# A change to a kernel

A Trainium2 kernel in raw Bass. Each change is traced through the code before it is run; then its result is given, and at the end why.

## The inputs

From the reference program:

~~~python
D_MODEL = 1024
BATCH = 1
SEQ = 512
DEPTH = 2
N_A = DEPTH // 2
N_B = DEPTH - N_A
HEAD_DIM = 64
MEM_LEN = 256
N_MEM_HEADS = 4
MEM_WIDTH = N_MEM_HEADS * HEAD_DIM
MIX_WIDTH = D_MODEL - MEM_WIDTH
CONV_CH = MIX_WIDTH
CONV_WIDTH = 31
N_FOX_HEADS = MIX_WIDTH // HEAD_DIM
D_FF = 2816
FFN_CONV_WIDTH = 3
BLOCK_Q = 128
RMS_EPS = 1e-6
LN_EPS = 1e-5
ROPE_THETA = 10000.0
N_SB_HEADS = D_MODEL // (2 * HEAD_DIM)
N_DSA_HEADS = D_MODEL // (2 * HEAD_DIM)
N_IDX_HEADS = 4
IDX_DIM = 64
DSA_TOPK_MAX = 256
N_DIFF_HEADS = D_MODEL // (2 * HEAD_DIM)
DIFF_DIM = HEAD_DIM
D_FF_2 = ((-(-8 * D_MODEL // 3)) + 255) // 256 * 256
SB_W = N_SB_HEADS * HEAD_DIM
DSA_W = N_DSA_HEADS * HEAD_DIM
EVEN_SPLITS = (SB_W, SB_W, SB_W, DSA_W, HEAD_DIM, HEAD_DIM, N_IDX_HEADS * IDX_DIM, IDX_DIM, N_IDX_HEADS)
EVEN_IN = sum(EVEN_SPLITS)
EVEN_OUT = SB_W + DSA_W
DIFF_W = N_DIFF_HEADS * 2 * DIFF_DIM
N_EVEN = (DEPTH + 1) // 2
N_ODD = DEPTH // 2
ALPHA = (2 * DEPTH) ** 0.25
def setup_inputs(seed=0):
    out = dict(first_inputs(seed))
    for name, value in second_inputs(seed + 1).items():
        if name != "x":
            out[name + "_2"] = value
    return out
def setup_inputs(seed=0):
    import zlib
    import numpy as np
    out = dict(_drawn_inputs(seed))
    spreads = {}
    factors = {'b_glu': 3.468,
     'ln_b': 3.742,
     'g_kv': 2.741,
     'g_mem': 8.0,
     'b_mod_2': 4.014,
     'lam_q1_2': 6.522,
     'lam_k1_2': 5.073,
     'lam_q2_2': 4.9,
     'lam_k2_2': 8.0,
     'subln_g_2': 22.841,
     'b_dw_f': 3.641}
    for name, (base, spread) in spreads.items():
        noise = np.random.default_rng([zlib.crc32(name.encode()), seed]).standard_normal(out[name].shape)
        drawn = base * np.exp(spread * noise) if base else spread * noise
        out[name] = jnp.asarray(drawn.astype(out[name].dtype))
    for name, factor in factors.items():
        out[name] = (out[name] * factor).astype(out[name].dtype)
    return out
~~~

## The kernel

This version passes the check below. Parts that the changes do not touch are left out, as marked.

~~~python
import itertools
import math
from contextlib import ExitStack
import concourse.bass as bass
from concourse import mybir
F32 = mybir.dt.float32
F32R = mybir.dt.float32r
B16 = mybir.dt.bfloat16
I32 = mybir.dt.int32
ACT = mybir.ActivationFunctionType
ALU = mybir.AluOpType
AX = mybir.AxisListType
P = 128
# ... lines 14 to 16 left out
QT = SEQ // P
MEM = 256
DH = 64
# ... lines 20 to 26 left out
RING = 6
OUT_BANK = 7
# ... lines 29 to 38 left out
STRIP = 256
# ... lines 40 to 43 left out
MOD_STRIP = 1024
MOD_PARTS = 12
# ... lines 46 to 50 left out
def build(nc, a, out):
    ctx = ExitStack()
    with ctx:
        def sb(name, shape, dt=F32, where=ctx):
# ... lines 55 to 65 left out
        before = sb("before", [P, P])
# ... lines 67 to 81 left out
        probsT = sb("probsT", [P, 2, 2, SEQ])
        small = sb("small", [P, 128])
        eps_rms, eps_ln = small[:, 0:1], small[:, 1:2]
        neg_lam, gate_bias = small[:, 2:3], small[:, 3:4]
# ... lines 86 to 90 left out
        neg_max, row_sum, row_inv = small[:, 16:32], small[:, 32:48], small[:, 48:64]
# ... lines 92 to 113 left out
        row_of, rows = {}, 0
# ... lines 115 to 119 left out
        with ExitStack() as side:
            hH = sb("hH", [P, KD, SEQ], F32R, side)
            hL = sb("hL", [P, KD, SEQ], F32R, side)
# ... lines 123 to 140 left out
        with ExitStack() as main:
            gH = sb("gH", [P, KD, SEQ], F32R, main)
            gL = sb("gL", [P, KD, SEQ], F32R, main)
# ... lines 144 to 160 left out
            gate = sb("gate", [P, SEQ], F32, main)
# ... lines 162 to 171 left out
            chosen = sb("chosen", [P, QT, SEQ], F32, main)
# ... lines 173 to 179 left out
        ps = ctx.enter_context(nc.psum_tensor("ps", [P, 8, SEQ], F32))
# ... lines 181 to 187 left out
        def at(t, k, lo=0, hi=SEQ):
# ... lines 189 to 193 left out
            def __init__(self, name, engine):
                self.sem = ctx.enter_context(nc.semaphore(name))
                self.count = START
                self.engine = engine
                Signal.made.append(self)
# ... lines 199 to 214 left out
        bank_read = [Signal("bank_read%d" % b, "pool") for b in range(RING)]
# ... lines 216 to 219 left out
        scaled, normed, gate_ready = Signal("scaled", "dve"), Signal("normed", "dve"), Signal("gate_ready", "dve")
        heads_taken, rows_in = Signal("heads_taken", "act"), Signal("rows_in", "pe")
        summed, sums_in, turned_heads = Signal("summed", "pe"), Signal("sums_in", "pe"), Signal("turned_heads", "pe")
        logits_in, turned_in, value_in = Signal("logits_in", "pe"), Signal("turned_in", "pe"), Signal("value_in", "pe")
# ... lines 224 to 232 left out
        squares, roots, highs = Signal("squares", "act"), Signal("roots", "act"), Signal("highs", "act")
        swapped, gates = Signal("swapped", "act"), Signal("gates", "act")
        ff_pre, ff_silu, ff_high = Signal("ff_pre", "act"), Signal("ff_silu", "act"), Signal("ff_high", "act")
        staged, exp_in, turned_act = Signal("staged", "act"), Signal("exp_in", "act"), Signal("turned_act", "act")
# ... lines 237 to 241 left out
        parts, lows = Signal("parts", "dve"), Signal("lows", "dve")
# ... lines 243 to 262 left out
            def __init__(self, form, kt, pieces, width, tokens, gain):
                self.n, self.slot, self.part = len(Strip.made), len(Strip.made) % 2, len(Strip.made) % SLOTS
                Strip.made.append(self)
                self.form, self.kt, self.pieces, self.width, self.tokens, self.gain = form, kt, pieces, width, tokens, gain
                Strip.landed[self.slot] += 16 * len(pieces)
                self.all_landed = Strip.landed[self.slot]
                wide = -(-tokens // (2 * P)) if form == "B" else -(-width // P)
                self.tiles = [Tile(self, f) for f in range(wide)]
                self.size = kt * width
# ... lines 272 to 279 left out
            def __init__(self, strip, f):
                self.strip, self.f = strip, f
                self.bank = next(Tile.ring)
                self.slot = len(Tile.made) % 4
                Tile.made.append(self)
                self.done = tile_done.reserve(1) + 1
                self.free = bank_read[self.bank].reserve(1)
                self.read = self.free + 1
# ... lines 288 to 327 left out
            def __init__(self, form, count, kt, pieces, take, width=STRIP, tokens=SEQ, gain=None, order=None):
                self.form, self.kt, self.take = form, kt, take
                self.strips = [Strip(form, kt, pieces(s), width, tokens, gain(s) if gain else None) for s in range(count)]
                for s, st in enumerate(self.strips):
                    st.run, st.s = self, s
                loads.extend(self.strips)
                self.prepare, self.order, self.errands = None, order, no_errands
                take.attach(self)
# ... lines 336 to 413 left out
        def columns(w, lo, n, k0=0, kt=KD):
            return span(w.rearrange("(k p) c -> p k c", p=P)[:, k0:k0 + kt, :], lo, n)
        def plain(w, lo=0, k0=0, kt=KD):
# ... lines 417 to 420 left out
            def __init__(self, signal_high, signal_low, tiles, first=0):
                self.signal_high, self.signal_low, self.first, self.tiles = signal_high, signal_low, first, tiles
                self.high0, self.low0 = signal_high.reserve(tiles), signal_low.reserve(tiles)
# ... lines 424 to 460 left out
            def __init__(self, dst, scale=1.0):
                self.dst, self.scale = dst, scale
# ... lines 463 to 471 left out
            def __init__(self, dst, n=SEQ, first=0, scale=1.0):
                self.dst, self.n, self.first, self.scale = dst, n, first, scale
# ... lines 474 to 478 left out
            def __init__(self, dst, scale=lambda s: 1.0):
                self.dst, self.scale = dst, scale
# ... lines 481 to 484 left out
        class TakeValues(Take):
            def __init__(self, dst):
                self.dst = dst
# ... lines 488 to 491 left out
            def scalar_tile(self, act, tile):
                if tile.f == 0:
                    to, values = self.halves(tile)
                    act.wait_ge(tile_done.sem, tile.done)
                    act.activation(to, values, ACT.Copy).then_inc(bank_read[tile.bank].sem, 1)
            def vector_tile(self, dve, tile):
                if tile.f == 1:
                    to, values = self.halves(tile)
# ... lines 500 to 502 left out
            def __init__(self, dst, root):
                self.dst, self.root = dst, root
# ... lines 505 to 514 left out
            def __init__(self, layer):
                self.layer = layer
# ... lines 517 to 523 left out
            def __init__(self, dst, scale=lambda f: 1.0):
                self.dst, self.scale = dst, scale
# ... lines 526 to 576 left out
        class TakeResidual(Take):
            def __init__(self, gain=None, then=None, norm=None, aside=None, step0=0):
                self.gain, self.then, self.norm, self.aside, self.step0 = gain, then, norm, aside, step0
# ... lines 580 to 602 left out
            def vector_take(self, dve, s, st):
# ... lines 604 to 615 left out
                first, second = st.tiles
# ... lines 617 to 636 left out
                if self.then == "split":
                    for tile in st.tiles:
                        k = 2 * s + tile.f
                        x, mine = xT[:, k, :], hH[:, k, :].bitcast(F32)
# ... lines 641 to 646 left out
        class TakeGlu(Take):
# ... lines 648 to 650 left out
            def scalar_take(self, act, s, st):
                value, gate_in = st.tiles
# ... lines 653 to 656 left out
            def vector_take(self, dve, s, st):
                value, gate_in = st.tiles
# ... lines 659 to 687 left out
        class TakeFF(Take):
            def __init__(self, first, conv=None):
                self.first, self.conv = first, conv
# ... lines 691 to 769 left out
            def vector_plain(self, dve):
                for s, st in self.numbered():
                    gate_in, value = st.tiles
# ... lines 773 to 780 left out
            def __init__(self, first=0, tiles=KD):
                self.first, self.tiles = first, tiles
                self.gate = Gate(highs, lows, tiles, first)
# ... lines 784 to 795 left out
        def spread_quarters(pe, bank, src, row=0):
# ... lines 797 to 809 left out
            def __init__(self, take, columns=False):
                self.take, self.gate, self.columns = take, take.gate, columns
                self.summed0, self.root0 = summed.reserve(2 if columns else 1), roots.reserve(2 if columns else 1)
                self.inverted0 = inverted.reserve(1)
# ... lines 814 to 834 left out
        class NormParts(Parts):
# ... lines 836 to 846 left out
            def tensor(self, pe):
# ... lines 848 to 853 left out
                if self.bname:
                    for tile in last:
                        pe.wait_ge(bank_read[tile.bank].sem, tile.read)
# ... lines 857 to 871 left out
            def scalar(self, act):
                act.wait_ge(summed.sem, self.summed0 + 1)
                if self.bname:
                    act.activation(quarter_mean, ps[:, 6, 0:P], ACT.Copy).then_inc(means.sem, 1)
# ... lines 876 to 880 left out
                for k in range(KD):
                    act.wait_ge(parts.sem, self.part0 + k + 1)
                    if self.modulated:
                        to_shift = shift_col[:, k:k + 1] if self.bname else mod[:, self.shift + k:self.shift + k + 1]
                        to_scale = mod_plus[:, self.scale + k:self.scale + k + 1]
                        act.activation(hH[:, k, :], xT[:, k, :], ACT.Identity, bias=to_shift, scale=to_scale).then_inc(highs.sem, 1)
                        act.wait_ge(lows.sem, self.gate.low0 + k - 3)
                        act.activation(tmpA[:, k % 4, :], xT[:, k, :], ACT.Identity, bias=to_shift, scale=to_scale).then_inc(plains.sem, 1)
                    else:
                        act.activation(xT[:, k, :], xT[:, k, :], ACT.Identity, bias=col(self.bname, self.k0 + k)
                                       ).then_inc(highs.sem, 1)
# ... lines 892 to 900 left out
            def low(self, dve, k):
                if self.modulated:
                    dve.wait_ge(plains.sem, self.plain0 + k + 1)
                    dve.tensor_tensor(hL[:, k, :], tmpA[:, k % 4, :], hH[:, k, :].bitcast(F32), ALU.subtract).then_inc(lows.sem, 1)
            def vector(self, dve):
                if self.bname:
# ... lines 907 to 918 left out
                    dve.reciprocal(quarter_std, quarter_var).then_inc(inverted.sem, 1)
                    dve.wait_ge(spread_out.sem, self.spread0 + 1)
                    self.centre(dve, 0)
                else:
                    dve.wait_ge(roots.sem, self.root0 + 1)
                    dve.reciprocal(quarter_inv, quarter_std).then_inc(inverted.sem, 1)
# ... lines 925 to 937 left out
        class Stage:
            apart = True
            def __init__(self):
                stages.append(self)
# ... lines 942 to 948 left out
            def __init__(self, prepare, *made, source=None, apart=False):
                super().__init__()
                self.prepare, self.runs, self.apart = prepare, made, apart
                self.sourceH, self.sourceL = source or (hH, hL)
                if isinstance(prepare, LateRoot):
                    made[0].prepare = prepare
# ... lines 955 to 966 left out
        class FeedForward(Stage):
            apart = False
# ... lines 969 to 1001 left out
        class Pair:
            def __init__(self, q, k, values, out, ready, keys=SEQ, masked=True, row=None, blend=False, folded=False):
                self.folded = folded
                self.q, self.k, self.values, self.out, self.ready = q, k, values, out, ready
                self.keys, self.masked, self.row, self.blend = keys, masked, row, blend
                self.heads = 1 if blend else 2
        class PairGate:
            def __init__(self, pairs):
                self.order = [p.out for p in pairs]
                self.high0, self.low0 = highs.reserve(len(pairs)), lows.reserve(len(pairs))
            def high(self, pe, k):
                if k in self.order:
                    pe.wait_ge(highs.sem, self.high0 + self.order.index(k) + 1)
            def low(self, pe, k):
                if k in self.order:
                    pe.wait_ge(lows.sem, self.low0 + self.order.index(k) + 1)
        class Gates(Parts):
            def __init__(self, *gates):
                self.gates, self.gate = gates, self
            def high(self, pe, k):
                for g in self.gates:
                    g.high(pe, k)
            def low(self, pe, k):
# ... lines 1025 to 1037 stand in the diff
                self.gate = PairGate(pairs) if norm is None else norm.attach(pairs)
                self.taken0 = heads_taken.reserve(len(pairs)) if norm else 0
                self.before = [(bank_read[b], bank_read[b].count) for first in sets for b in (first, first + 1) if b < RING]
                self.plan(pace)
            def plan(self, pace):
                tiles = [t for run in self.fill for st in run.strips for t in st.tiles]
# ... lines 1044 to 1048 left out
                upto = pace or self.slots
                for s in range(self.slots):
# ... lines 1051 to 1053 left out
                self.copies, self.takes = [[] for _ in range(self.slots + 3)], [[] for _ in range(self.slots + 3)]
                done = 0
                for s in range(self.slots):
                    done += self.steps[s]
                    for t, end in zip(tiles, ends):
                        if done - self.steps[s] < end <= done:
                            self.copies[s + 1].append(t)
                            self.takes[s + t.strip.run.take.lag].append(t)
            def seen(self, t):
# ... lines 1063 to 1079 stand in the diff
                    lo = hh * DH
                    mm = pe.matmul(ps[:, bank + hh, 0:seen], pair.q[lo:lo + DH, qt * P:qt * P + P], pair.k[lo:lo + DH, 0:seen],
                                   start=True, stop=True)
                    if not pair.masked or pair.folded:
                        mm.then_inc(logits_in.sem, 1)
                if pair.masked and not pair.folded:
                    for hh in range(2):
                        pe.matmul(ps[:, bank + hh, seen - P:seen], ident16[:, :], causal16[:, :], start=False, stop=True,
                                  skip_group_check=True).then_inc(logits_in.sem, 1)
            def turn(self, pe, t):
                n, pair, qt = self.units[t]
                pe.wait_ge(scaled.sem, self.scaled0 + t + 1)
                for hh in range(pair.heads):
                    for k in range(self.seen(t) // P):
                        mm = pe.transpose(ps[:, self.bank(t) + hh, k * P:k * P + P], self.prob(t, hh)[:, k * P:k * P + P], ident[:, :])
                mm.then_inc(turned_in.sem, 1)
            def value(self, pe, t):
                n, pair, qt = self.units[t]
# ... lines 1098 to 1113 stand in the diff
                for run in self.fill:
                    for st in run.strips:
                        for tile in st.tiles:
                            yield from run.tile_steps(pe, tile, *self.source)
            def tensor(self, pe):
                for signal, count in self.before:
                    pe.wait_ge(signal.sem, count)
                fill, units = self.filling(pe), len(self.units)
                for s in range(self.slots):
                    half = -(-self.steps[s] // 2)
                    if s < units:
# ... lines 1125 to 1147 stand in the diff
                        for hh in range(2):
                            c = self.mine(s) + hh
                            act.wait_ge(max_in.sem, self.max0 + 2 * s + hh + 1)
# ... lines 1151 to 1162 stand in the diff
                            split_high(act, tile.strip.n + 2)
                    if self.norm:
                        self.norm.scalar_slot(act, s)
                    if self.beside:
# ... lines 1167 to 1172 stand in the diff
                    if s < units:
                        n, pair, qt = self.units[s]
                        seen, bank = self.seen(s), self.bank(s)
                        for hh in range(2):
                            c = self.mine(s) + hh
                            m = neg_max[:, c:c + 1]
                            dve.wait_ge(logits_in.sem, self.logits0 + 2 * s + hh + 1)
                            if pair.row is None:
                                dve.tensor_reduce(m, ps[:, bank + hh, 0:seen], AX.X, ALU.max, negate=True).then_inc(max_in.sem, 1)
                            else:
# ... lines 1183 to 1209 stand in the diff
                        self.beside.vector_slot(dve, s)
                if self.beside:
                    self.beside.vector_rest(dve)
# ... lines 1213 to 1226 stand in the diff
                self.norm = norm
            def high(self, pe, k):
                if k == 0:
                    pe.wait_ge(normed.sem, self.norm.normed0 + HeadNorm.FIRST)
                if k == 1:
                    self.norm.mean(pe, 1)
# ... lines 1233 to 1235 left out
        class HeadNorm:
            FIRST = 6
            def attach(self, pairs):
                n = len(pairs)
# ... lines 1240 to 1242 left out
                self.heads = [range(0, self.FIRST), range(self.FIRST, n)]
# ... lines 1244 to 1247 left out
            def bank(self, n):
                return 2 * (n % 2) if n < self.FIRST else 13 - n
            def quarters(self, batch):
                return (acc, accq)[batch][:, 0:P]
            def mean(self, pe, batch):
                if batch == 0:
                    for signal, count in self.free:
                        pe.wait_ge(signal.sem, count)
                heads = self.heads[batch]
# ... lines 1257 to 1272 left out
            def take_scalar(self, act, n):
                act.activation(difQ[:, n, :], ps[:, OUT_BANK, :], ACT.Copy).then_inc(heads_taken.sem, 1)
# ... lines 1275 to 1281 left out
            def high(self, act, n):
                act.wait_ge(normed.sem, self.normed0 + n + 1)
                act.activation(gH[:, n, :], difK[:, n, :], ACT.Copy).then_inc(highs.sem, 1)
# ... lines 1285 to 1299 left out
            def invert(self, dve, batch):
                dve.wait_ge(roots.sem, self.root0 + batch + 1)
                dve.reciprocal(self.quarters(batch), self.quarters(batch)).then_inc(inverted.sem, 1)
# ... lines 1303 to 1307 left out
            def low(self, dve, n):
                dve.wait_ge(highs.sem, self.gate.high0 + n + 1)
                dve.tensor_tensor(gL[:, n, :], difK[:, n, :], gH[:, n, :].bitcast(F32), ALU.subtract).then_inc(lows.sem, 1)
# ... lines 1311 to 1329 left out
        class GateRows:
            def __init__(self, forget, mixed, first):
                self.forget, self.mixed, self.first = forget, mixed, first
            def load(self, pool):
# ... lines 1334 to 1336 left out
                for p in range(FOX // 2):
                    if p >= 2:
                        pool.wait_ge(max_in.sem, self.mixed.max0 + 8 * (self.first + p - 1))
                    for hh in range(2):
                        h = 2 * p + hh
                        pool.dma_start(gate_rows[:, p % 2, hh, :], gate_kept[h].partition_broadcast(P)).then_inc(rows_landed[p % 2], 16)
        class Tokens:
            def __init__(self, tiles, arrived, first):
                self.tiles, self.arrived, self.first = tiles, arrived, first
                self.root0, self.normed0 = roots.reserve(len(tiles)), normed.reserve(len(tiles))
# ... lines 1347 to 1353 left out
            def scale(self, dve):
                for t, (src, to) in enumerate(self.tiles):
                    c = self.first + t
                    dve.wait_ge(roots.sem, self.root0 + t + 1)
                    dve.reciprocal(tok_inv[:, c:c + 1], tok_std[:, c:c + 1])
                    dve.drain()
                    dve.tensor_scalar(to, src, tok_inv[:, c:c + 1], None, ALU.mult).then_inc(normed.sem, 1)
        class TokenGate:
            def __init__(self, tokens):
                self.tokens = tokens
                self.turned0 = turned_heads.reserve(KD)
                self.high0, self.low0 = highs.reserve(KD), lows.reserve(KD)
            def turn(self, pe, k):
                if k == 0:
                    pe.wait_ge(normed.sem, self.tokens.normed0 + QT)
                if k >= 2:
                    pe.wait_ge(lows.sem, self.low0 + k - 1)
                for t, (src, to) in enumerate(self.tokens.tiles):
                    last = pe.transpose(ps[:, 6 + k % 2, t * P:t * P + P], to[:, k * P:k * P + P], ident[:, :])
                last.then_inc(turned_heads.sem, 1)
            def high(self, pe, k):
# ... lines 1375 to 1378 left out
                pe.wait_ge(highs.sem, self.high0 + k + 1)
            def low(self, pe, k):
                pe.wait_ge(lows.sem, self.low0 + k + 1)
            def take_high(self, act, k):
                act.wait_ge(turned_heads.sem, self.turned0 + k + 1)
                act.activation(hH[:, k, :], ps[:, 6 + k % 2, :], ACT.Copy, scale=col("g_mix", k)).then_inc(highs.sem, 1)
            def take_low(self, dve, k):
                dve.wait_ge(highs.sem, self.high0 + k + 1)
                dve.scalar_tensor_tensor(hL[:, k, :], ps[:, 6 + k % 2, :], col("g_mix", k), hH[:, k, :].bitcast(F32), ALU.mult, ALU.subtract
                                         ).then_inc(lows.sem, 1)
        class RawTurn:
            def __init__(self):
                self.turned0, self.taken0 = turned_heads.reserve(KD), heads_taken.reserve(KD)
                self.turned = self.turned0 + KD
# ... lines 1393 to 1399 left out
            def take(self, act, k):
                act.wait_ge(turned_heads.sem, self.turned0 + k + 1)
                act.activation(xT[:, k, :], ps[:, 6 + k % 2, :], ACT.Copy).then_inc(heads_taken.sem, 1)
        class MemTurn:
            def __init__(self, tokens, raw_turn):
                self.tokens, self.raw_turn = tokens, raw_turn
                self.turned0 = turned_heads.reserve(KD // 2)
                self.high0, self.low0 = highs.reserve(KD // 2), lows.reserve(KD // 2)
            def steps(self, pe):
                pe.wait_ge(normed.sem, self.tokens.normed0 + 2)
                pe.wait_ge(heads_taken.sem, self.raw_turn.taken0 + KD)
                for i in range(KD // 2):
                    pe.wait_ge(lows.sem, self.low0 + i - 1)
# ... lines 1413 to 1418 left out
            def take_high(self, act, i):
                act.wait_ge(turned_heads.sem, self.turned0 + i + 1)
# ... lines 1421 to 1430 left out
        class Modulation:
# ... lines 1432 to 1434 left out
            def __init__(self):
                self.summed0 = mod_summed.reserve(MOD_PARTS)
                self.formed0, self.turned0 = mod_formed.reserve(4 * MOD_PARTS), mod_turned.reserve(MOD_PARTS)
                self.rows0, self.taken0 = mod_rowed.reserve(MOD_PARTS), mod_taken.reserve(MOD_PARTS)
            def load(self, pool, first, parts):
                for n in range(first * KD, (first + parts) * KD):
# ... lines 1441 to 1443 left out
                    layer, lo = p // (MOD_PARTS // 2), p % (MOD_PARTS // 2) * MOD_STRIP
# ... lines 1445 to 1469 left out
            def turn(self, pe, p):
                pe.wait_ge(mod_rowed.sem, self.rows0 + p + 1)
                for c in range(self.TURNS):
                    last = pe.transpose(ps[:, self.BANK, c * P:c * P + P], mod_rows[:, c * P:c * P + P], ident[:, :])
                last.then_inc(mod_turned.sem, 1)
# ... lines 1475 to 1489 left out
            def __init__(self, modulation, first, parts):
                self.modulation, self.first, self.parts = modulation, first, parts
                self.adds, self.forms, self.turns, self.settles, self.biases = {}, {}, {}, {}, set()
# ... lines 1493 to 1550 left out
            def bank(self, j):
                return 7 - (j - self.BY_PE[0]) % 2
# ... lines 1553 to 1602 left out
            def __init__(self, conv):
                self.conv, self.gate = conv, Gate(highs, lows, NCONV)
                self.free = [(bank_read[b], bank_read[b].count) for b in range(2)]
                self.sums0, self.square0, self.summed0 = sums_in.reserve(1), squares.reserve(NCONV + 1), summed.reserve(NCONV)
                self.root0, self.part0 = roots.reserve(1), parts.reserve(NCONV)
                self.mean0, self.spread0, self.inverted0 = means.reserve(1), spread_out.reserve(2), inverted.reserve(1)
                self.plain0 = plains.reserve(NCONV)
# ... lines 1610 to 1671 left out
            def __init__(self, norm, pairs):
                self.norm, self.pairs, self.gate = norm, pairs, self
# ... lines 1674 to 1822 left out
            def __init__(self):
                self.ready0, self.made0 = angles_in.reserve(1), tables_made.reserve(1)
# ... lines 1825 to 1874 left out
        class Choose:
# ... lines 1876 to 1885 left out
            def tensor(self, pe, st):
                i = self.order[st.n]
                if i == 2:
# ... lines 1889 to 1893 left out
                    for n in (1, 2):
                        pe.wait_ge(rotated.sem, self.sparse.turned0 + n + 1)
                for n in self.scored_in.get(i, ()):
                    h, qt = self.units[n]
# ... lines 1898 to 1900 left out
                    lo, seen = h % 2 * DH, (qt + 1) * P
                    pe.matmul(ps[:, 6 + n % 2, 0:seen], ixQ[lo:lo + DH, h // 2, qt * P:qt * P + P], spK[lo:lo + DH, 1, 0:seen],
                              start=True, stop=True).then_inc(index_in.sem, 1)
            def scalar(self, act, st):
# ... lines 1905 to 1913 left out
                for n in self.scored_in.get(i, ()):
                    h, qt = self.units[n]
                    seen = (qt + 1) * P
                    act.wait_ge(index_in.sem, self.index0 + n + 1)
                    act.wait_ge(scored.sem, self.used0 + n - 3)
                    act.activation(angle[:, n % 4, 0:seen], ps[:, 6 + n % 2, 0:seen], ACT.Relu, scale=SCALE).then_inc(relus.sem, 1)
            def vector(self, dve, st):
# ... lines 1921 to 1924 left out
                for n in self.scored_in.get(i, ()):
                    h, qt = self.units[n]
                    seen = (qt + 1) * P
                    dve.wait_ge(relus.sem, self.relu0 + n + 1)
                    weight, to = spV[:, qt, DH + h:DH + h + 1], chosen[:, qt, 0:seen]
                    if h == 0:
                        dve.tensor_scalar(to, angle[:, n % 4, 0:seen], weight, None, ALU.mult).then_inc(scored.sem, 1)
                    else:
                        dve.scalar_tensor_tensor(to, angle[:, n % 4, 0:seen], weight, to, ALU.mult, ALU.add).then_inc(scored.sem, 1)
                    if qt == QT - 1:
                        dve.drain()
                if i == 3:
                    for qt in range(1, QT):
                        mine = chosen[:, qt, qt * P:qt * P + P]
                        dve.tensor_tensor(mine, mine, causal[:, :], ALU.add)
                    dve.drain()
                for _ in range(self.rounds_in.get(i, 0)):
                    self.round(dve)
            def round(self, dve):
                for qt in range(1, QT):
                    dve.max(top8[:, qt - 1, :], chosen[:, qt, 0:(qt + 1) * P])
                dve.drain()
                for qt in range(1, QT):
                    t = chosen[:, qt, 0:(qt + 1) * P]
                    dve.match_replace(t, top8[:, qt - 1, :], t, TAKEN)
                dve.drain()
            def rounds(self, dve, count):
                for _ in range(min(count, self.rounds_left)):
                    self.round(dve)
                self.rounds_left -= min(count, self.rounds_left)
            def finish(self, dve):
                for qt in range(1, QT):
                    t = chosen[:, qt, 0:(qt + 1) * P]
                    dve.tensor_scalar(t, t, LOWEST, MASKED, ALU.is_gt, ALU.mult)
        class Stick(Stage):
            apart = False
            FIRST = {0: 0, 1: 512, 3: 896, 2: 1024}
            PAIRS = 4
            def __init__(self, choose, runs):
                super().__init__()
                self.choose, self.runs = choose, runs
                self.free = {b: (bank_read[b], bank_read[b].count) for b in range(RING)}
                n = 2 * self.PAIRS
                self.z0, self.keep0, self.suffix0 = stick_z.reserve(n), stick_keep.reserve(n), stick_suffix.reserve(n)
                self.sum0, self.wt0, self.pv0 = stick_sum.reserve(2 * n), stick_wt.reserve(2 * n), stick_pv.reserve(self.PAIRS)
                self.gate = Gate(highs, lows, self.PAIRS)
            def z(self, h):
                return ps[:, 3 * h:3 * h + 3, :].rearrange("p b n -> p (b n)")
            def bank(self, i):
                return 7 - i % 2
# ... lines 1975 to 1978 left out
            def logits(self, pe, i):
# ... lines 1980 to 1982 left out
                for k, f in self.FIRST.items():
# ... lines 1984 to 1989 left out
                    for h in range(2):
                        lo = h * DH
# ... lines 1992 to 1997 left out
            def sums(self, pe, i, h):
                z, kept, later = self.z(h), keep[:, h, :], suffix[:, h, :]
# ... lines 2000 to 2006 left out
                add(z[:, 2 * P:4 * P], neg_ones, later[:, 0:2 * P]).then_inc(stick_sum.sem, 1)
# ... lines 2008 to 2011 left out
                add(z[:, one + 2 * P:one + 3 * P], neg_ones, later[:, 2 * P:3 * P]).then_inc(stick_sum.sem, 1)
            def values(self, pe, i):
                pe.wait_ge(stick_wt.sem, self.wt0 + 4 * i + 3)
                if i == 0:
                    self.taken(pe, self.runs[2])
                    pe.wait_ge(relus.sem, self.choose.relu0 + len(self.choose.units))
                if i >= 2:
                    pe.wait_ge(lows.sem, self.gate.low0 + i - 1)
                for k in range(QT):
# ... lines 2021 to 2023 left out
                    for h in range(2):
                        lo = i * P + h * DH
# ... lines 2026 to 2036 left out
            def take_high(self, act, i):
                act.wait_ge(stick_pv.sem, self.pv0 + i + 1)
                act.activation(gH[:, i, :], ps[:, self.bank(i), :], ACT.Copy).then_inc(highs.sem, 1)
            def scalar(self, act):
                fetch_table(act, ACT.Softplus)
                for i in range(self.PAIRS):
# ... lines 2043 to 2048 left out
                    for h in range(2):
                        for part, (lo, hi) in enumerate(((0, SEQ), (SEQ, 1280))):
                            act.wait_ge(stick_sum.sem, self.sum0 + 4 * i + 2 * h + part + 1)
                            act.activation(stick_w[:, h, lo:hi], self.z(h)[:, lo:hi], ACT.Exp).then_inc(stick_wt.sem, 1)
# ... lines 2053 to 2055 left out
            def add_later(self, dve, i, h):
                kept, later = keep[:, h, :], suffix[:, h, :]
# ... lines 2058 to 2064 left out
            def take_low(self, dve, i):
                dve.wait_ge(highs.sem, self.gate.high0 + i + 1)
                dve.tensor_tensor(gL[:, i, :], ps[:, self.bank(i), :], gH[:, i, :].bitcast(F32), ALU.subtract).then_inc(lows.sem, 1)
# ... lines 2068 to 2077 left out
        class Output(Stage):
            apart = False
            def __init__(self, norm):
                super().__init__()
                self.norm = norm
                self.turn0, self.act0, self.dve0 = turned_heads.reserve(KD), turned_act.reserve(QT), turned_dve.reserve(QT)
            def tensor(self, pe):
                self.norm.tensor(pe)
                for n in range(KD):
                    h, t = n // QT, n % QT
                    if n >= 4:
                        pe.wait_ge(turned_act.sem, self.act0 + (n - 3) // 2)
# ... lines 2090 to 2095 left out
            def scalar(self, act):
                self.norm.scalar(act)
                for n in range(1, KD, 2):
                    h, t = n // QT, n % QT
                    act.wait_ge(turned_heads.sem, self.turn0 + n + 1)
                    act.activation(tok_out[:, t, h * 512:h * 512 + 512], ps[:, n % 4, :], ACT.Copy).then_inc(turned_act.sem, 1)
# ... lines 2102 to 2107 left out
            def store(self, sp):
                for n in range(KD):
                    h, t = n // QT, n % QT
                    if n % 2:
                        sp.wait_ge(turned_act.sem, self.act0 + n // 2 + 1)
# ... lines 2113 to 2134 left out
        opening.norm = ConvNorm(opening.conv)
        mem_mixed.before.append((conv_begun, opening.conv.begun0 + NCONV))
        heads = (gH, gL)
# ... lines 2138 to 2161 left out
        rest = Run("A", 5, KD, lambda s: strip_of(w_b if order[s][0] == "q" else w, order[s][1] * STRIP),
# ... lines 2163 to 2165 left out
        def fox_row(p):
            def row(dve, hh, qt):
                if hh == 0 and qt == 0:
                    dve.wait_ge(rows_landed[p % 2], 32 * (p // 2 + 1))
                return gate_rows[:, p % 2, hh, :]
            return row
        def fox_pair(p):
            key = made(ahead, 1, p % 2) if p < 2 else made(rest, 2 * (p // 2) - 1, p % 2)
            return Pair(foxQ[:, p, :], foxK[:, p, :], lambda k, hh: foxV[:, k, p * P + hh * DH:p * P + hh * DH + DH], p,
                        both(made(rest, 2 * (p // 2), p % 2), key), row=fox_row(p))
        def fox_values_ready(pe):
            for st in fox_values.strips:
# ... lines 2178 to 2184 stand in the diff
        Products(Gates(mixed.gate), Run("A", 4, KD, plain(a["w_out"][1]), residual), source=heads)
        last = TakeResidual(then="squares")
        conv_ff(1, residual, last)
        def modulate(l, chunk):
            return 48 * l + KD * chunk
        def gated_ff(l, residual, last):
# ... lines 2191 to 2206 left out
        for run in even_runs:
            run.errands = choose
        stick = Stick(choose, stick_runs)
        def sparse_pair(p):
            return Pair(spQ[:, p, :], spK[:, 0, :], lambda k, hh: spV[:, k, 0:DH], 4 + p,
                        both(made(sparse_q, p // 2, p % 2), sparse_run.take.keys_ready), row="chosen", folded=True)
# ... lines 2213 to 2219 stand in the diff
        gated_ff(0, residual, last)
        w_o = a["w_in_odd_2"][0]
        def strip_pairs(first):
            return lambda s: pairs_of(w_o, 0, w_o, D)(first + s)
        def dif_take(first):
            return TakeRope(lambda s, f: (difK if f else difQ)[:, first + s, :], lambda f: 1.0 if f else SCALE)
# ... lines 2226 to 2229 left out
        rest = Run("A", 6, KD, strip_pairs(2), dif_take(2))
        def dif_row(p):
            def row(dve, hh, qt):
                if p == hh == qt == 0:
# ... lines 2234 to 2246 left out
        mixed = Mixed([dif_pair(p) for p in range(8)], (3, 5), (rest,), pace=24, values_ready=dif_values_ready, norm=HeadNorm())
# ... lines 2248 to 2275 left out
        def _(pool):
# ... lines 2277 to 2308 left out
            pool.wait_ge(value_in.sem, fox_mixed.value0 + len(fox_mixed.units))
            pool.wait_ge(max_in.sem, fox_mixed.max0 + 2 * len(fox_mixed.units))
# ... lines 2311 to 2362 left out
~~~

## The check

Each version is built for the chip and then run in the instruction-level simulator with its race detector on. The run must end, and the outputs must be finite and agree with the reference within bounds. A version can fail by a data race, a semaphore race, a deadlock, NaN or inf, wrong values, a read of memory that it has not written, or a refusal by the build. The simulator fills memory that was never written with NaN and refuses most reads of bytes that still belong to an earlier tile.

## Change 1, to the kernel above

~~~diff
--- before.py
+++ after.py
@@ -1025,13 +1025,20 @@
                 for g in self.gates:
                     g.low(pe, k)
         class Mixed(Stage):
-            def __init__(self, pairs, sets, fill=(), pace=None, values_ready=None, apart=False, source=(hH, hL), norm=None, beside=None):
+            def __init__(self, pairs, sets, fill=(), pace=None, values_ready=None, apart=False, source=(hH, hL), norm=None, beside=None,
+                         deep=None, deep_sets=None, outs=None, first_use=()):
                 super().__init__()
                 self.pairs, self.sets, self.fill, self.apart, self.source = pairs, sets, fill, apart, source
                 self.values_ready, self.norm, self.beside = values_ready, norm, beside
                 self.units = [(n, pair, qt) for n, pair in enumerate(pairs) for qt in range(QT)]
                 n = len(self.units)
-                self.slots = n + 3
+                self.deep, self.outs, self.first_use = n if deep is None else deep, outs or [OUT_BANK] * len(pairs), dict(first_use)
+                self.banks = [(sets if t < self.deep else deep_sets)[t % len(sets if t < self.deep else deep_sets)] for t in range(n)]
+                self.buffers = list(sets) + [b for b in deep_sets or () if b not in sets]
+                lags = [1 if t >= self.deep else 0 for t in range(n)]
+                self.slots = n + 3 + lags[-1]
+                self.scaled_at, self.turned_at, self.valued_at, self.taken_at = [[[t for t in range(n) if t + later + lags[t] == s]
+                                                                                  for s in range(self.slots + 2)] for later in (0, 1, 2, 3)]
                 self.logits0, self.max0, self.exp0 = logits_in.reserve(2 * n), max_in.reserve(2 * n), exp_in.reserve(2 * n)
                 self.scaled0, self.turned0, self.tact0 = scaled.reserve(n), turned_in.reserve(n), turned_act.reserve(n)
                 self.value0 = value_in.reserve(n)
@@ -1063,17 +1070,23 @@
                 n, pair, qt = self.units[t]
                 return (qt + 1) * P if pair.masked else pair.keys
             def bank(self, t):
-                return self.sets[t % len(self.sets)]
+                return self.banks[t]
+            def out(self, n):
+                return ps[:, self.outs[n], :]
             def prob(self, t, hh):
-                u = t % len(self.sets)
+                u = self.buffers.index(self.banks[t])
                 return tmpB[:, 2 * u + hh, :] if u < 2 else tmpA[:, hh, :]
             def mine(self, t):
                 return 2 * (t % 8)
             def logits(self, pe, t):
                 n, pair, qt = self.units[t]
                 seen, bank = self.seen(t), self.bank(t)
-                if t >= len(self.sets):
-                    pe.wait_ge(turned_act.sem, self.tact0 + t - len(self.sets) + 1)
+                used = [e for e in range(t) if self.banks[e] == bank]
+                if used:
+                    pe.wait_ge(turned_act.sem, self.tact0 + used[-1] + 1)
+                else:
+                    for signal, count in self.first_use.get(bank, ()):
+                        pe.wait_ge(signal.sem, count)
                 if qt == 0:
                     pair.ready(pe)
                 for hh in range(2):
@@ -1098,16 +1111,20 @@
                 pe.wait_ge(turned_act.sem, self.tact0 + t + 1)
                 if t == 0 and self.values_ready:
                     self.values_ready(pe)
-                if qt == 0 and n:
-                    if self.norm is None:
-                        pe.wait_ge(lows.sem, self.gate.low0 + n)
+                if qt == 0:
+                    used = [e for e in range(n) if self.outs[e] == self.outs[n]]
+                    if not used:
+                        for signal, count in self.first_use.get(self.outs[n], ()):
+                            pe.wait_ge(signal.sem, count)
+                    elif self.norm is None:
+                        pe.wait_ge(lows.sem, self.gate.low0 + used[-1] + 1)
                     else:
                         pe.wait_ge(heads_taken.sem, self.taken0 + n)
                 blocks = self.seen(t) // P
                 for k in range(blocks):
                     for hh in range(pair.heads):
                         lo, rows = (0, P) if pair.blend else (hh * DH, DH)
-                        mm = pe.matmul(ps[lo:lo + rows, OUT_BANK, qt * P:qt * P + P], pair.values(k, hh),
+                        mm = pe.matmul(self.out(n)[lo:lo + rows, qt * P:qt * P + P], pair.values(k, hh),
                                        probsT[:, t % 2, hh, k * P:k * P + P], start=(k == 0), stop=(k == blocks - 1))
                 mm.then_inc(value_in.sem, 1)
             def filling(self, pe):
@@ -1125,23 +1142,34 @@
                         self.logits(pe, s)
                     for _ in range(half):
                         next(fill)
-                    if 1 <= s <= units:
-                        self.turn(pe, s - 1)
-                    if 2 <= s <= units + 1:
-                        self.value(pe, s - 2)
+                    for t in self.turned_at[s]:
+                        self.turn(pe, t)
+                    for t in self.valued_at[s]:
+                        self.value(pe, t)
                     for _ in range(self.steps[s] - half):
                         next(fill)
                     if self.norm:
                         self.norm.tensor_slot(pe, s)
                     if self.beside:
                         self.beside.tensor_slot(pe, s)
+                if self.norm is None and self.outs[-2] != OUT_BANK:
+                    pe.wait_ge(lows.sem, self.gate.low0 + len(self.pairs) - 1)
                 if self.beside:
                     self.beside.tensor_rest(pe)
+            def copy_turned(self, act, t):
+                heads, seen, bank = self.units[t][1].heads, self.seen(t), self.bank(t)
+                act.wait_ge(turned_in.sem, self.turned0 + t + 1)
+                act.wait_ge(value_in.sem, self.value0 + t - 1)
+                act.activation(probsT[:, t % 2, 0:heads, 0:seen], ps[:, bank:bank + heads, 0:seen], ACT.Copy).then_inc(turned_act.sem, 1)
             def scalar(self, act):
                 units = len(self.units)
                 for s in range(self.slots + 1):
-                    if 3 <= s <= units + 2 and self.units[s - 3][2] == QT - 1:
-                        self.take_scalar(act, self.units[s - 3][0])
+                    for t in self.taken_at[s]:
+                        if self.units[t][2] == QT - 1:
+                            self.take_scalar(act, self.units[t][0])
+                    for t in self.turned_at[s]:
+                        if t >= self.deep:
+                            self.copy_turned(act, t)
                     if s < units:
                         n, pair, qt = self.units[s]
                         seen, bank = self.seen(s), self.bank(s)
@@ -1151,12 +1179,9 @@
                             to = self.prob(s, hh)[:, 0:seen]
                             act.activation(to, ps[:, bank + hh, 0:seen] if pair.row is None else to, ACT.Exp, bias=neg_max[:, c:c + 1],
                                            scale=1.0 if pair.row is None else -1.0, accum_out=row_sum[:, c:c + 1]).then_inc(exp_in.sem, 1)
-                    if 1 <= s <= units:
-                        t = s - 1
-                        heads, seen, bank = self.units[t][1].heads, self.seen(t), self.bank(t)
-                        act.wait_ge(turned_in.sem, self.turned0 + t + 1)
-                        act.wait_ge(value_in.sem, self.value0 + t - 1)
-                        act.activation(probsT[:, t % 2, 0:heads, 0:seen], ps[:, bank:bank + heads, 0:seen], ACT.Copy).then_inc(turned_act.sem, 1)
+                    for t in self.turned_at[s]:
+                        if t < self.deep:
+                            self.copy_turned(act, t)
                     for tile in self.copies[s]:
                         tile.strip.run.take.scalar_tile(act, tile)
                         if tile is tile.strip.tiles[-1]:
@@ -1167,6 +1192,22 @@
                         self.beside.scalar_slot(act, s)
                 if self.beside:
                     self.beside.scalar_rest(act)
+            def scale(self, dve, t):
+                n, pair, qt = self.units[t]
+                seen = self.seen(t)
+                c = self.mine(t)
+                first, second = self.prob(t, 0)[:, 0:seen], self.prob(t, 1)[:, 0:seen]
+                inv = row_inv[:, c:c + 2]
+                dve.wait_ge(exp_in.sem, self.exp0 + 2 * t + 2)
+                dve.reciprocal(inv, row_sum[:, c:c + 2])
+                dve.drain()
+                if pair.blend:
+                    dve.tensor_scalar(second, second, inv[:, 1:2], neg_lam, ALU.mult, ALU.mult)
+                    dve.drain()
+                    dve.scalar_tensor_tensor(first, first, inv[:, 0:1], second, ALU.mult, ALU.add).then_inc(scaled.sem, 1)
+                else:
+                    dve.tensor_scalar(first, first, inv[:, 0:1], None, ALU.mult)
+                    dve.tensor_scalar(second, second, inv[:, 1:2], None, ALU.mult).then_inc(scaled.sem, 1)
             def vector(self, dve):
                 units = len(self.units)
                 for s in range(self.slots + 1):
@@ -1183,27 +1224,16 @@
                                 row = chosen[:, qt, 0:seen] if pair.row == "chosen" else pair.row(dve, hh, qt)[:, 0:seen]
                                 dve.tensor_tensor_reduce(out=self.prob(s, hh)[:, 0:seen], in0=ps[:, bank + hh, 0:seen], in1=row, scale=-1.0,
                                                          scalar=-LOWEST, op0=ALU.add, op1=ALU.min, accum_out=m).then_inc(max_in.sem, 1)
-                    if 3 <= s <= units + 2 and self.units[s - 3][2] == QT - 1:
-                        self.take_vector(dve, self.units[s - 3][0])
+                    for t in self.taken_at[s]:
+                        if self.units[t][2] == QT - 1:
+                            self.take_vector(dve, self.units[t][0])
                     for tile in self.takes[s]:
                         tile.strip.run.take.vector_tile(dve, tile)
                     for tile in self.copies[s - 1] if s else ():
                         if tile is tile.strip.tiles[-1]:
                             split_low(dve, tile.strip.n + 2)
-                    if s < units:
-                        c = self.mine(s)
-                        first, second = self.prob(s, 0)[:, 0:seen], self.prob(s, 1)[:, 0:seen]
-                        inv = row_inv[:, c:c + 2]
-                        dve.wait_ge(exp_in.sem, self.exp0 + 2 * s + 2)
-                        dve.reciprocal(inv, row_sum[:, c:c + 2])
-                        dve.drain()
-                        if pair.blend:
-                            dve.tensor_scalar(second, second, inv[:, 1:2], neg_lam, ALU.mult, ALU.mult)
-                            dve.drain()
-                            dve.scalar_tensor_tensor(first, first, inv[:, 0:1], second, ALU.mult, ALU.add).then_inc(scaled.sem, 1)
-                        else:
-                            dve.tensor_scalar(first, first, inv[:, 0:1], None, ALU.mult)
-                            dve.tensor_scalar(second, second, inv[:, 1:2], None, ALU.mult).then_inc(scaled.sem, 1)
+                    for t in self.scaled_at[s]:
+                        self.scale(dve, t)
                     if self.norm:
                         self.norm.vector_slot(dve, s)
                     if self.beside:
@@ -1213,14 +1243,14 @@
             def take_scalar(self, act, n):
                 act.wait_ge(value_in.sem, self.value0 + QT * n + QT)
                 if self.norm is None:
-                    act.activation(gH[:, self.pairs[n].out, :], ps[:, OUT_BANK, :], ACT.Copy).then_inc(highs.sem, 1)
+                    act.activation(gH[:, self.pairs[n].out, :], self.out(n), ACT.Copy).then_inc(highs.sem, 1)
                 else:
                     self.norm.take_scalar(act, n)
             def take_vector(self, dve, n):
                 if self.norm is None:
                     k = self.pairs[n].out
                     dve.wait_ge(highs.sem, self.gate.high0 + n + 1)
-                    dve.tensor_tensor(gL[:, k, :], ps[:, OUT_BANK, :], gH[:, k, :].bitcast(F32), ALU.subtract).then_inc(lows.sem, 1)
+                    dve.tensor_tensor(gL[:, k, :], self.out(n), gH[:, k, :].bitcast(F32), ALU.subtract).then_inc(lows.sem, 1)
         class NormGate(PairGate):
             def __init__(self, norm, pairs):
                 super().__init__(pairs)
@@ -2178,7 +2208,9 @@
                 for tile in st.tiles:
                     fox_values.take.ready(pe, tile)
         mixed = Mixed([mem_pair(q_mem1[:, p, :], 1, p, 6 + p, made(ahead, 0, p)) for p in range(2)] + [fox_pair(p) for p in range(6)],
-                      (3, 5), (rest,), pace=22, values_ready=fox_values_ready)
+                      (3, 5), (rest,), pace=22, values_ready=fox_values_ready, deep=24, deep_sets=(0, 3, 5),
+                      outs=[OUT_BANK] * 6 + [2, OUT_BANK], first_use={b: [(bank_read[e], bank_read[e].count) for e in late]
+                                                                     for b, late in ((0, (0, 1)), (2, (2,)))})
         rows, fox_mixed = GateRows(forget.take, mixed, 2), mixed
         use_banks(*range(RING))
         residual = TakeResidual(then="split", norm=("g_ffn", KD))
@@ -2213,7 +2245,8 @@
         def sparse_values_ready(pe):
             pe.wait_ge(sparse_values.sem, choose.values0 + 1)
             pe.wait_ge(lows.sem, stick.gate.low0 + 3)
-        mixed = Mixed([sparse_pair(p) for p in range(4)], (1, 3, 5), values_ready=sparse_values_ready)
+        mixed = Mixed([sparse_pair(p) for p in range(4)], (1, 3, 5), values_ready=sparse_values_ready, deep=0, deep_sets=(1, 3, 5),
+                      outs=[0, OUT_BANK, 0, OUT_BANK], first_use={5: [(lows, stick.gate.low0 + stick.PAIRS)]})
         mixed.before.append((stick_wt, stick.wt0 + 4 * stick.PAIRS))
         residual, last = TakeResidual(modulate(0, 2), "sums"), TakeResidual(modulate(0, 5), "sums")
         Products(Gates(stick.gate, mixed.gate), Run("A", 4, KD, plain(a["w_out_even_2"][0]), residual), source=heads)
~~~

### Trace

1. The diff, hunk by hunk.
 - `__init__`: new arguments `deep, deep_sets, outs, first_use`; a bank per unit in `self.banks`; prob buffers keyed by bank; lag lists `scaled_at` to `taken_at`; `self.slots` grows by `lags[-1]`.
 - `bank`, `out`, `prob`, `logits`: per-unit bank, per-pair output bank, waits by last user of the bank.
 - `value`: output-bank wait by last user; the matmul writes `self.out(n)`.
 - `tensor`: turn and value by list; a closing wait on `lows`.
 - `scalar`: `copy_turned` before the exp for deep units, after it otherwise.
 - `vector`: `scale` moved out and driven by `scaled_at`.
 - `take_scalar`, `take_vector`: read `self.out(n)`.
 - Fox call: deep from 24, banks (0,3,5), pair 6 out to bank 2. Sparse call: deep 0, outs 0,7,0,7, `first_use` on bank 5.

2. Default calls (difference attention and the opening memory stage). `deep` is n, so lags are 0 and `slots` is n+3 as before. `used[-1]` equals t - len(sets), the old wait. `taken_at[s]` holds s-3, matching the old guard. With a norm, n=0 finds `used` empty and no `first_use`; n>0 waits `heads_taken` as before. `self.outs[-2]` is reached only without a norm and needs two pairs; the constructor of `mem_mixed` is left out, but four memory heads make two pairs. Same order as before.

3. Fox units. Eight pairs, 32 units, slots 36. Units 0-23 alternate banks 3 and 5. Units 24-31 take 0,3,5,0,3,5,0,3. Each unit holds bank and bank+1, so the sets are {0,1}, {3,4}, {5,6}; outputs use 7 and, for pair 6, 2. No overlap inside the stage.

4. Does the changeover reuse a bank early? Unit 25 on bank 3 waits `turned_act` for unit 22, unit 26 on bank 5 for unit 23, unit 27 on bank 0 for unit 24. The prob buffers follow: `buffers` is [3,5,0], so bank 0 maps to `tmpA[:, hh]`. The wait on the copy also covers the PE reads of the buffer, as `copy_turned` waits `turned_in`. Reuse is ordered.

5. First use of bank 0 at unit 24: the wait covers `bank_read[0]` and `bank_read[1]` at counts taken in the call's arguments, after `rest` was built, and tiles reserve at construction. Bank 2 is likewise waited at unit 24's value (n=6). Could the wait lock up? With pace 22 the fill ends at slot 21; ACT copies run at `s + 1` = 22. DVE takes run at 21 + `lag`. DVE at slot 24 waits first for logits(24), so a bank release by DVE with lag 3 would deadlock; lag 2 lands at 23. The lag and the take of `rest` are left out. Pair 6's own `ready` was already required at slot 24, for tile f=0 of the last strips. No printed line shows a cycle.

6. Does someone else hold `tmpA` at slot 24? The printed users are `NormParts`, in another stage. The fill's take is left out. Nothing printed conflicts.

7. Slot walk over the changeover. Unit 23: scaled 23, turned 24, valued 25, taken 26. Unit 24: scaled 25, turned 26, valued 27, taken 28. ACT slot 24 runs exp(24), then copies 23; slot 25 copies nothing; slot 26 copies 24, then exp(26). Logits(26) needs copy 23, from ACT slot 24. Logits(27) needs copy 24, from ACT slot 26, which needs turn(24) in PE slot 26. All point backwards.

8. Outputs of fox. Pairs 1-5 wait `low0 + n`, as before. Pair 6 uses bank 2 with its `first_use`. Pair 7 finds `used[-1]` = 5 and waits `low0 + 6`. After the stage the ring is 0-5, so bank 2 could be overwritten by the residual products while ACT and DVE still read pair 6. The closing line waits `low0 + 7`, and a low itself waits for its high. Banks 0,1 and 3-5: each value waits `turned_act`, the final read of the logits banks. The reuse is covered.

9. Sparse steady state: 16 units, all lag 1, slots 20. At slot s PE runs logits(s), turn(s-2), value(s-3); ACT runs take(s-4), copy(s-2), exp(s); DVE runs max(s), take(s-4), scale(s-1). Logits(s) waits copy s-3 (ACT slot s-1). Turn(s-2) waits scale s-2 (DVE slot s-1). Copy(s-2) waits turn(s-2), in PE slot s, and value s-4, in PE slot s-1. Take(s-4) waits value s-4. The last unit, 15, is taken at slot 19, within `range(self.slots + 1)`. No cycle.

10. `probsT` has two slots. `copy_turned(t)` waits `value0 + t - 1`, hence value t-2, the previous reader of slot t%2. The statistics columns repeat every 8 units, while scale runs one slot late; exp(t+8) follows turn(t+6) through the copy, so scale(t) is long done.

11. Sparse entry. Stick's z holds banks 0-5 and its outputs 7,6,7,6. The stage starts after `stick_wt` reaches `stick.wt0 + 16`, so the final exponentials have read z. Bank 0, a new output bank with no `first_use`, is therefore free. Logits(2) writes banks 5 and 6. In the old order, turn(0) in slot 1 waited on DVE work queued behind stick's `take_low(3)`; the lag moves that turn after logits(2). The new `first_use` waits four stick lows, covering bank 6. Bank 7 is first written by pair 1 at unit 4; before it, `sparse_values_ready` at unit 0 waits three lows, so the i=2 reader of bank 7 is done.

12. Sparse outputs: pair 2 waits pair 0's low, pair 3 waits pair 1's. Pair 0's low is taken at slot 7 and pair 2's value begins at slot 11, so no lock. The closing wait `low0 + 3` frees bank 0 for `w_out_even_2`.

13. `scale` itself: same operands, drains between reciprocal and its reader and between the blend steps; `neg_lam` still a per-partition scalar. The drain follows the Trainium skill's vector page, which says a same-engine read-after-write of a [P,1] scalar is stale without separation. PSUM reads stay on ACT and DVE, matmul output stays in one bank.

14. Weighing. No printed line gives a fault. The riskiest new access is pair 6's output in bank 2 ahead of the residual ring, closed by the `lows` wait in `tensor`; next is logits(2) on bank 6, closed by the sparse `first_use`. Residual doubt sits in the hidden lag and `tmpA` use of the fox fill. The forecast is a pass.

Verdict before the run: it passes the check (chance of passing: 80 in 100).

### Result

The version failed with a data race.

~~~text
RaceCondition: Single-core race (core 0)
READ(chosen) without proper synchronization with prior op WRITE(chosen) which is DVE instruction #1437, but this READ is only synchronized with DVE instructions through #1436.
Prior Instruction I-19885 : DVE TensorScalarPtr out=[dt.float32@chosen_set+512:[[2048, 128], [1, 256]]] in=[dt.float32@chosen_set+512:[[2048, 128], [1, 256]], -300000000000000000000000000000000000000, -1267650600228229400000000000000] op0=AluOpType.is_gt reverse0=False op1=AluOpType.mult reverse1=False apply_transpose=False is_tensor_scalar_addr=False is_scalar_tensor_tensor=False is_tensor_tensor_scan=False negate_second_output=False 
Current Instruction I-19895 : DVE TENSOR_TENSOR_REDUCE_ADD_MIN wait:S[logits_in]>=99 out=[dt.float32@tmpB_set+1024:[[2048, 128], [1, 256]], dt.float32@small_set+18:[[128, 128], [1, 1]]] in=[dt.float32@ps_set+1536:[[4096, 128], [1, 256]], dt.float32@chosen_set+512:[[2048, 128], [1, 256]], 300000000000000000000000000000000000000, -1] isa_opcode=174 verify=True op_name=TENSOR_TENSOR_REDUCE_ADD_MIN rd1_en=True subdim=0 shape=CustomDveShape.TTSS imm2=0.0 row=2 perf_max=0 stateful=False 
~~~

## Trying a fix

The message names DVE write #1437, the `is_gt`/`mult` of `Choose.finish` on `chosen` at offset 512, width 256: `qt` 1. The reader also runs on DVE. Its `ps_set+1536` is bank 3 and `small_set+18` is `neg_max` column 2, so it is the max of sparse unit 1, `hh` 0. `finish` ends without a drain. Before the change, slot 0 ran max(0), on `qt` 0 only, then `scale` work with `dve.drain()`, so slot 1 read drained data. `deep=0` gives unit 0 lag 1, so `scaled_at` moves that work to slot 1, behind max(1). `logits_in` orders PE, not the DVE write. The repair must complete all three writes before slot 1. A drain at the end of `finish` does so and keeps the lag; units 2 and 3 read the other two writes.

~~~diff
--- before.py
+++ after.py
@@ -1987,4 +1987,5 @@
                     t = chosen[:, qt, 0:(qt + 1) * P]
                     dve.tensor_scalar(t, t, LOWEST, MASKED, ALU.is_gt, ALU.mult)
+                dve.drain()
         class Stick(Stage):
             apart = False
~~~

The new drain stands after the `qt` 1 to 3 writes and before any sparse max, whatever slot `scale` takes. It waits only for earlier DVE work, so it adds no semaphore count and no cycle. The same lost drain could expose another hazard in slot 1, likely only in left-out stick code that touches `tmpB`. The run had reached the sparse stage, so the fox changeover probably holds; the later banks, outputs and closing wait were traced as ordered. A pass is likely. Chance of passing: 86 in 100.

The patched version passed the check.

The pass confirms the cure: the order `scaled_at` took away now comes from `finish`; nothing was run on a chip. "The repair must complete all three writes before slot 1" is too strong: slot 1 reads only the `qt` 1 write, and `scale(0)`'s drain precedes slot 2. The lag stays. The call of `finish` is left out; the message shows its `qt` 1 write ahead of unit 1's max, but that the drain stands before any sparse max, as the try says, is not printed. If the call precedes the stage, a drain before `Mixed.vector`'s loop should serve too.

## Why change 1 failed

The rule, from the message, is that issue order on DVE does not order a write before a read.

On a chip harm is unlikely (not run): two more `finish` writes and unit 0's two reduces intervene, and the vector page measured one intervening DVE op removing the stale read in its cases.

The trace in hindsight. Step 9 counted rightly but stopped short. It recorded "DVE runs max(s), take(s-4), scale(s-1)" and tested the new order only for cycles. It did not ask what the drain inside the delayed `scale` had ordered on DVE. Step 13 looked at drains only inside `scale`. No step listed what the removed block's `dve.drain()` had separated, and no step visited `chosen`. The question to ask was which earlier DVE writes the sparse reduces read; `row = chosen[:, qt, 0:seen] if pair.row == "chosen"` leads from `vector` back to `finish`.

Step 14's "No printed line gives a fault" was false, since `finish` and the reduce in `vector` are both printed, and it placed its residual doubt in the fox fill instead. The trace named no fault at all.

To carry over. When a change delays or removes a block that contains a `drain`, list every earlier write on that engine which the drain separated from later reads, including writes made by the preceding stage, and check that something still separates each pair.
